# A change to a kernel

A Trainium2 kernel in Tile. Each change is traced through the code before it is run; then its result is given, and at the end why.

## The reference

~~~python
import math
import jax, jax.numpy as jnp
from jax import lax
import numpy as np
D_MODEL = 2048
BATCH = 1
SEQ = 512
DEPTH = 1
EPS = 1e-6
MLA_HEADS = 8
QK_NOPE_DIM = 128
QK_ROPE_DIM = 64
V_HEAD_DIM = 128
QK_HEAD_DIM = QK_NOPE_DIM + QK_ROPE_DIM
Q_LORA_RANK = 512
KV_LORA_RANK = 512
MLA_WIDTH = MLA_HEADS * V_HEAD_DIM
CONV_GROUPS = 8
CONV_GROUP_DIM = 128
CONV_WIDTH = CONV_GROUPS * CONV_GROUP_DIM
MIX_WIDTH = MLA_WIDTH + CONV_WIDTH
CONV_KERNEL = 3
ROPE_THETA = 10000.0
Q_BLOCK = 128
IN_SPLITS = (Q_LORA_RANK, KV_LORA_RANK, QK_ROPE_DIM, CONV_WIDTH, CONV_WIDTH, CONV_WIDTH)
IN_WIDTH = sum(IN_SPLITS)
D_FF = 5632
kernel_name = "hymba_mla_shortconv_convffn_encoder_block"
def rmsnorm(x, g):
    xf = x.astype(jnp.float32)
    y = xf * lax.rsqrt(jnp.mean(xf * xf, axis=-1, keepdims=True) + EPS)
    return (y * g.astype(jnp.float32)).astype(x.dtype)
def conv3_centred(h, w):
    hp = jnp.pad(h, ((0, 0), (1, 1), (0, 0)))
    return hp[:, :-2] * w[0] + hp[:, 1:-1] * w[1] + hp[:, 2:] * w[2]
def rope_tables(seq, dim, dtype):
    pos = jnp.arange(seq, dtype=jnp.float32)
    inv_freq = 1.0 / (ROPE_THETA ** (jnp.arange(0, dim, 2, dtype=jnp.float32) / dim))
    ang = pos[:, None] * inv_freq[None, :]
    return jnp.cos(ang).astype(dtype), jnp.sin(ang).astype(dtype)
def apply_rope(x, cos, sin):
    half = x.shape[-1] // 2
    x1, x2 = x[..., :half], x[..., half:]
    c = cos[None, :, None, :]
    s = sin[None, :, None, :]
    return jnp.concatenate([x1 * c - x2 * s, x1 * s + x2 * c], axis=-1)
def dense_bidirectional_attention(q, k, v):
    b, s, h, dqk = q.shape
    dv = v.shape[-1]
    nb = s // Q_BLOCK
    scale = 1.0 / math.sqrt(dqk)
    qb = q.reshape(b, nb, Q_BLOCK, h, dqk).transpose(1, 0, 2, 3, 4)
    def one_block(q_blk):
        scores = jnp.einsum('bqhd,bkhd->bhqk', q_blk, k).astype(jnp.float32) * scale
        probs = jax.nn.softmax(scores, axis=-1).astype(v.dtype)
        return jnp.einsum('bhqk,bkhd->bqhd', probs, v)
    out = lax.map(one_block, qb)
    return out.transpose(1, 0, 2, 3, 4).reshape(b, s, h, dv)
def setup_inputs(seed: int = 0) -> dict:
    key = jax.random.key(seed)
    ks = jax.random.split(key, 20)
    f32 = jnp.float32
    def w(k, shape, fan_in):
        return jax.random.normal(k, shape, f32) * (fan_in ** -0.5)
    def gain(k, shape):
        return 1.0 + 0.02 * jax.random.normal(k, shape, f32)
    L = DEPTH
    return {
        "x": jax.random.normal(ks[0], (BATCH, SEQ, D_MODEL), f32),
        "attn_norm_g": gain(ks[1], (L, D_MODEL)),
        "w_in": w(ks[2], (L, D_MODEL, IN_WIDTH), D_MODEL),
        "q_a_norm_g": gain(ks[3], (L, Q_LORA_RANK)),
        "kv_a_norm_g": gain(ks[4], (L, KV_LORA_RANK)),
        "w_q_b": w(ks[5], (L, Q_LORA_RANK, MLA_HEADS * QK_HEAD_DIM), Q_LORA_RANK),
        "w_kv_b": w(ks[6], (L, KV_LORA_RANK, MLA_HEADS * (QK_NOPE_DIM + V_HEAD_DIM)), KV_LORA_RANK),
        "sc_conv_w": w(ks[7], (L, CONV_KERNEL, CONV_WIDTH), CONV_KERNEL),
        "out_norm_attn_g": gain(ks[8], (L, MLA_WIDTH)),
        "out_norm_conv_g": gain(ks[9], (L, CONV_WIDTH)),
        "w_o": w(ks[10], (L, MIX_WIDTH, D_MODEL), MIX_WIDTH),
        "ffn_norm_g": gain(ks[11], (L, D_MODEL)),
        "w_ffn_up": w(ks[12], (L, D_MODEL, 2 * D_FF), D_MODEL),
        "ffn_conv_w": w(ks[13], (L, CONV_KERNEL, 2 * D_FF), CONV_KERNEL),
        "ffn_conv_b": 0.01 * jax.random.normal(ks[14], (L, 2 * D_FF), f32),
        "w_ffn_down": w(ks[15], (L, D_FF, D_MODEL), D_FF),
        "final_norm_g": gain(ks[16], (D_MODEL,)),
    }
def reference(x, attn_norm_g, w_in, q_a_norm_g, kv_a_norm_g, w_q_b, w_kv_b,
              sc_conv_w, out_norm_attn_g, out_norm_conv_g, w_o, ffn_norm_g,
              w_ffn_up, ffn_conv_w, ffn_conv_b, w_ffn_down, final_norm_g):
    b, s, _ = x.shape
    cos, sin = rope_tables(s, QK_ROPE_DIM, x.dtype)
    split_points = list(np.cumsum(IN_SPLITS)[:-1])
    for l in range(DEPTH):
        h = rmsnorm(x, attn_norm_g[l])
        z = h @ w_in[l]
        c_q, c_kv, k_rope, gate_b, gate_c, sc_h = jnp.split(z, split_points, axis=-1)
        q = (rmsnorm(c_q, q_a_norm_g[l]) @ w_q_b[l]).reshape(b, s, MLA_HEADS, QK_HEAD_DIM)
        q = jnp.concatenate([q[..., :QK_NOPE_DIM], apply_rope(q[..., QK_NOPE_DIM:], cos, sin)], axis=-1)
        kv = (rmsnorm(c_kv, kv_a_norm_g[l]) @ w_kv_b[l]).reshape(b, s, MLA_HEADS, QK_NOPE_DIM + V_HEAD_DIM)
        k_nope, v = kv[..., :QK_NOPE_DIM], kv[..., QK_NOPE_DIM:]
        k_pe = apply_rope(k_rope[:, :, None, :], cos, sin)
        k = jnp.concatenate([k_nope, jnp.broadcast_to(k_pe, (b, s, MLA_HEADS, QK_ROPE_DIM))], axis=-1)
        attn = dense_bidirectional_attention(q, k, v).reshape(b, s, MLA_WIDTH)
        y_conv = gate_b * conv3_centred(gate_c * sc_h, sc_conv_w[l])
        merged = jnp.concatenate([rmsnorm(attn, out_norm_attn_g[l]),
                                  rmsnorm(y_conv, out_norm_conv_g[l])], axis=-1)
        x = x + merged @ w_o[l]
        h = rmsnorm(x, ffn_norm_g[l])
        u = conv3_centred(h @ w_ffn_up[l], ffn_conv_w[l]) + ffn_conv_b[l]
        g, val = u[..., :D_FF], u[..., D_FF:]
        x = x + (jax.nn.silu(g) * val) @ w_ffn_down[l]
    return rmsnorm(x, final_norm_g)
_first_inputs = setup_inputs
def setup_inputs(seed=0):
    import zlib
    import numpy as np
    out = dict(_first_inputs(seed))
    spreads = {}
    factors = {'q_a_norm_g': 5.785,
     'kv_a_norm_g': 3.702,
     'out_norm_attn_g': 5.523,
     'out_norm_conv_g': 5.283,
     'ffn_norm_g': 5.075,
     'ffn_conv_b': 8.0,
     'final_norm_g': 2.907}
    for name, (base, spread) in spreads.items():
        noise = np.random.default_rng([zlib.crc32(name.encode()), seed]).standard_normal(out[name].shape)
        drawn = base * np.exp(spread * noise) if base else spread * noise
        out[name] = __import__('jax').numpy.asarray(drawn.astype(out[name].dtype))
    for name, factor in factors.items():
        out[name] = (out[name] * factor).astype(out[name].dtype)
    return out
_narrow_inputs = setup_inputs
def setup_inputs(seed=0):
    out = dict(_narrow_inputs(seed))
    wider = {'out_norm_attn_g': 3.41, 'out_norm_conv_g': 3.41, 'ffn_conv_b': 3.01, 'final_norm_g': 3.26}
    for name, times in wider.items():
        mean = out[name].mean()
        out[name] = (mean + times * (out[name] - mean)).astype(out[name].dtype)
    return out
_drawn_inputs = setup_inputs
def setup_inputs(seed=0):
    import zlib
    import numpy as np
    out = dict(_drawn_inputs(seed))
    spreads = {}
    factors = {}
    for name, (base, spread) in spreads.items():
        noise = np.random.default_rng([zlib.crc32(name.encode()), seed]).standard_normal(out[name].shape)
        drawn = base * np.exp(spread * noise) if base else spread * noise
        out[name] = __import__('jax').numpy.asarray(drawn.astype(out[name].dtype))
    for name, factor in factors.items():
        out[name] = (out[name] * factor).astype(out[name].dtype)
    return out
~~~

## The kernel

This version passes the check below. Parts that the changes do not touch are left out, as marked.

~~~python
from contextlib import ExitStack
import numpy as np
import concourse.bass as bass
import concourse.tile as tile
from concourse import bass_isa, mybir
from concourse._compat import with_exitstack
from concourse.masks import make_identity
F32 = mybir.dt.float32
F32R = mybir.dt.float32r
AF = mybir.ActivationFunctionType
ALU = mybir.AluOpType
P = 128
T = 512
TB = T // P
D = 2048
KD = D // P
H = 8
NOPE = 128
ROPE = 64
DV = 128
RANK = 512
KR = RANK // P
CW = 1024
KC = CW // P
FF = 5632
NF = FF // P
EPS = 1e-6
SCALE = float(1.0 / np.sqrt(np.float32(NOPE + ROPE)))
UW = 1024
NT = 80
NPLAIN = 4
AHEAD = 4
HT = T // 2
FILL = 3
WARM = 8
CHUNKS = [8, 8, 8, 8, 8, 4]
_VEC = {}
_n = 0
for _name, _w in (("q_g", KR), ("kv_g", KR), ("sc_w", 3 * KC), ("oa_g", KC), ("oc_g", KC),
                  ("ffn_g", KD), ("fin_g", KD), ("ff_w", 3 * 2 * NF), ("ff_b", 2 * NF)):
    _VEC[_name] = _n
    _n += _w
NVEC = _n
def unit_list():
    u = []
    u += [("lat", g, i) for g in range(2) for i in range(8)]
    u += [("kr",)]
    u += [("conv", i, s, j) for i in range(KC) for s in "chb" for j in range(2)]
    u += [("v", p) for p in range(H // 2)]
    u += [("qr", q) for q in range(H // 4)]
    u += [("qk", h) for h in range(H)]
    u += [("oa", n) for n in range(KD)]
    u += [("oc", n) for n in range(KD)]
    f0 = 0
    for c, w in enumerate(CHUNKS):
        for f in range(f0, f0 + w):
            for s in range(2):
                u += [("up", s, f, j) for j in range(2)]
        if c < len(CHUNKS) - 2:
            u += [("down", c, n) for n in range(KD)]
        f0 += w
    c = len(CHUNKS) - 2
    u += [("down", c, n) for n in range(KD)]
    u += [("last", n) for n in range(KD // 2)]
    return u
UNITS = unit_list()
UIDX = {k: i for i, k in enumerate(UNITS)}
def pack_weights(w_in, w_q_b, w_kv_b, w_o, w_up, w_down):
    wall = np.empty((len(UNITS), P, UW), np.float32)
    def kblock(w, k0, nk, cols):
        return w[k0 * P:(k0 + nk) * P][:, cols].reshape(nk, P, -1).transpose(1, 0, 2).reshape(P, -1)
    r0 = 2 * RANK
    z0 = r0 + ROPE
    conv0 = {"b": z0, "c": z0 + CW, "h": z0 + 2 * CW}
    qd = NOPE + ROPE
    starts = np.concatenate([[0], np.cumsum(CHUNKS)])
    for i, u in enumerate(UNITS):
        k = u[0]
        if k == "lat":
            wall[i] = kblock(w_in, 2 * u[2], 2, slice(u[1] * RANK, (u[1] + 1) * RANK))
        elif k == "kr":
            wall[i] = kblock(w_in, 0, KD, slice(r0, z0))
        elif k == "conv":
            c = conv0[u[2]] + u[1] * P
            wall[i] = kblock(w_in, 8 * u[3], 8, slice(c, c + P))
        elif k == "qr":
            for j in range(2):
                h = 4 * u[1] + 2 * j
                cols = np.concatenate([np.arange(h * qd + NOPE, (h + 1) * qd), np.arange((h + 1) * qd + NOPE, (h + 2) * qd)])
                wall[i][:, j * RANK:(j + 1) * RANK] = kblock(w_q_b, 0, KR, cols)
        elif k == "qk":
            h = u[1]
            wall[i][:, :RANK] = kblock(w_q_b, 0, KR, slice(h * qd, h * qd + NOPE))
            wall[i][:, RANK:] = kblock(w_kv_b, 0, KR, slice(h * (NOPE + DV), h * (NOPE + DV) + NOPE))
        elif k == "v":
            cols = np.concatenate([np.arange(h * (NOPE + DV) + NOPE, (h + 1) * (NOPE + DV)) for h in range(2 * u[1], 2 * u[1] + 2)])
            wall[i] = kblock(w_kv_b, 0, KR, cols)
        elif k == "oa":
            wall[i] = kblock(w_o, 0, 8, slice(u[1] * P, (u[1] + 1) * P))
        elif k == "oc":
            wall[i] = kblock(w_o, 8, 8, slice(u[1] * P, (u[1] + 1) * P))
        elif k == "up":
            c = u[1] * FF + u[2] * P
            wall[i] = w_up[:, c:c + P].reshape(8, 2, P, P)[:, u[3]].transpose(1, 0, 2).reshape(P, UW)
        elif k == "down":
            wall[i] = kblock(w_down, int(starts[u[1]]), 8, slice(u[2] * P, (u[2] + 1) * P))
        elif k == "last":
            for j in range(2):
                n = 2 * u[1] + j
                wall[i][:, j * RANK:(j + 1) * RANK] = kblock(w_down, int(starts[-2]), 4, slice(n * P, (n + 1) * P))
    return wall
class Item:
    def __init__(self, pe, key=None, part=slice(0, UW), posts=(), source=None):
        self.pe, self.key, self.part, self.posts, self.source = pe, key, part, list(posts), source
@with_exitstack
def encoder_block(ctx: ExitStack, tc: tile.TileContext, gx, wall, vecs, rot, out):
    nc = tc.nc
    cpool = ctx.enter_context(tc.tile_pool(name="cpool", bufs=1))
    tp = ctx.enter_context(tc.tile_pool(name="tp", bufs=NT))
    sp = ctx.enter_context(tc.tile_pool(name="sp", bufs=2))
    wraw = ctx.enter_context(tc.tile_pool(name="wraw", bufs=8))
    wsp = ctx.enter_context(tc.tile_pool(name="wsp", bufs=3))
    dram = ctx.enter_context(tc.tile_pool(name="dram", bufs=1, space=bass.MemoryType.DRAM))
    psum = ctx.enter_context(tc.tile_pool(name="psum", bufs=8, space=bass.MemoryType.PSUM))
    def tile_r():
        return tp.tile([P, T], F32R, tag="t", name="t")
    def pair():
        return tile_r(), tile_r()
    def ztile():
        return tp.tile([P, T], F32, tag="t", name="t")
    def ltile():
        return tp.tile([P, T], F32, tag="t", name="l")
    def ptile():
        return psum.tile([P, T], F32, tag="ps", name="ps")
    ones = cpool.tile([P, P], F32, name="ones")
    nc.gpsimd.memset(ones, 1.0)
    ident = cpool.tile([P, P], F32, name="ident")
    make_identity(nc, ident)
    first = cpool.tile([P, KD + T], F32, name="first")
    ga = first[:, :KD]
    vec = cpool.tile([P, NVEC], F32, name="vec")
    nvec = cpool.tile([P, 3 * NF], F32, name="nvec")
    cs = []
    warm = ptile()
    for _ in range(WARM):
        nc.tensor.matmul(warm[:, :P], lhsT=ones, rhs=ones, start=True, stop=True)
    def tables():
        nc.sync.dma_start(vec, vecs)
        taps = vec[:, _VEC["ff_w"]:_VEC["ff_b"]].rearrange("p (i f) -> p i f", i=3)[:, :, NF:]
        nc.vector.tensor_scalar(out=nvec.rearrange("p (i f) -> p i f", i=3), in0=taps, scalar1=-1.0, scalar2=None, op0=ALU.mult)
        for i in range(2):
            cs.append(ztile())
            nc.sync.dma_start(cs[i], rot[:, i, :])
    def x_dram(k):
        return gx[:, KD + k * T:KD + (k + 1) * T]
    def col(name, i):
        c = _VEC[name] + i
        return vec[:, c:c + 1]
    def tt(o, a, b, op, eng=None):
        (eng or nc.vector).tensor_tensor(out=o, in0=a, in1=b, op=op)
    def split(dst, src, eng=None):
        nc.scalar.copy(out=dst[0], in_=src)
        tt(dst[1], src, dst[0].bitcast(F32), ALU.subtract, eng)
    def split_scaled(dst, src, g):
        nc.scalar.activation(dst[0], src, AF.Copy, scale=g)
        nc.vector.scalar_tensor_tensor(out=dst[1], in0=src, scalar=g, in1=dst[0].bitcast(F32),
                                       op0=ALU.mult, op1=ALU.subtract)
    def mm(ps, w, x, start, stop):
        nc.tensor.matmul(ps, lhsT=w, rhs=x, start=start, stop=stop)
    def mm3(ps, w, s, x, start, stop, wide=slice(None)):
        mm(ps, w[0][:, s], x[0][:, wide], start, False)
        mm(ps, w[0][:, s], x[1][:, wide], False, False)
        mm(ps, w[1][:, s], x[0][:, wide], False, stop)
    def load_unit(key, part=slice(0, UW)):
        n = part.stop - part.start
        raw = wraw.tile([P, UW], F32, tag="raw", name="raw")[:, :n]
        if key == ("lat", 0, 0):
            for j in range(2):
                s = slice(j * RANK, (j + 1) * RANK)
                nc.sync.dma_start(raw[:, s], wall[UIDX[key], :, s])
        else:
            nc.sync.dma_start(raw, wall[UIDX[key], :, part])
        return raw
    def split_unit(key, part, raw):
        n = part.stop - part.start
        hi = wsp.tile([P, UW], F32R, tag="hi", name="hi")
        lo = wsp.tile([P, UW], F32R, tag="lo", name="lo")
        if key[0] == "kr":
            r = raw.rearrange("p (k c) -> p k c", c=ROPE)
            w = [z.rearrange("p (k c) -> p k c", c=P) for z in (hi, lo)]
            for j in range(2):
                split((w[j][:, :, :ROPE], w[j][:, :, ROPE:]), r[:, 8 * j:8 * j + 8, :])
            return w
        if key == ("lat", 0, 0):
            for j in range(2):
                s = slice(j * RANK, (j + 1) * RANK)
                if j:
                    x_in(1)
                split((hi[:, s], lo[:, s]), raw[:, s])
            return hi, lo
        split((hi[:, :n], lo[:, :n]), raw)
        return hi, lo
    def run(items, between):
        todo = [i for i, it in enumerate(items) if it.key is not None or it.source is not None]
        raws, ready, due = [], {}, {}
        loaded = nsplit = 0
        def load():
            nonlocal loaded
            if loaded < len(todo):
                it = items[todo[loaded]]
                raws.append(it.source[0]() if it.source else load_unit(it.key, it.part))
                for f in between.get(loaded, ()):
                    f()
                loaded += 1
        for _ in range(3):
            load()
        for i, it in enumerate(items):
            while raws and len(ready) < (3 if items[todo[nsplit]].source else 2):
                j = todo[nsplit]
                raw = raws.pop(0)
                ready[j] = items[j].source[1]() if items[j].source else split_unit(items[j].key, items[j].part, raw)
                nsplit += 1
                while loaded < min(len(todo), nsplit + (AHEAD if items[todo[min(loaded, len(todo) - 1)]].source else 3)):
# ... lines 224 to 235 left out
    items = []
    def add(pe, key=None, part=slice(0, UW), posts=()):
        it = Item(pe, key, part, posts)
        items.append(it)
        return it
    class Squares:
        def __init__(self, n=T):
            self.n, self.acc, self.more = n, None, []
        def add(self, src, eng=None):
            if self.acc is None:
                self.acc = ztile()[:, :self.n]
                nc.scalar.activation(self.acc, src, AF.Square)
                return
            sq = ztile()[:, :self.n]
            nc.scalar.activation(sq, src, AF.Square)
            tt(self.acc, self.acc, sq, ALU.add, eng)
        def add_late(self, src):
            sq = ztile()[:, :self.n]
            nc.scalar.activation(sq, src, AF.Square)
            self.more.append(sq)
    class Rstd:
        def __init__(self, sq, width, nb=TB):
            self.sq, self.width, self.nb = sq, width, nb
        def sums(self, _):
            self.ps = ptile()[:, :self.nb]
            parts = [self.sq.acc, *self.sq.more]
            for b in range(self.nb):
                for i, a in enumerate(parts):
                    mm(self.ps[:, b:b + 1], a[:, b * P:(b + 1) * P], ones[:, 0:1], i == 0, i == len(parts) - 1)
        def chain(self):
            nb = self.nb
            v = sp.tile([P, 5, TB], F32, tag="st", name="st")
# ... lines 268 to 277 left out
        def spread(self, _):
            self.ps2 = ptile()[:, :self.nb * P]
            mm(self.ps2, ones, self.dg, True, True)
        def take(self):
            self.r = ztile()[:, :self.nb * P]
            nc.scalar.copy(out=self.r, in_=self.ps2)
    def stats_sums(r):
        add(r.sums, posts=[(1, r.chain)])
    def stats_spread(r, posts=()):
        add(r.spread, posts=[(1, r.take), *posts])
    sq1 = Squares()
    h, xs = [], []
    def x_load(*ks):
        for k in ks:
            xs.append(ltile() if k else first[:, KD:])
            if k:
                nc.sync.dma_start(xs[k], x_dram(k))
            else:
                nc.sync.dma_start(first, gx[:, :KD + T])
# ... lines 297 to 309 left out
    def lat_pe(g, i):
        def pe(w):
            for kk in range(2):
                k = 2 * i + kk
                for j in range(KR):
                    if k == 0:
                        ps_lat[g, j] = ptile()
                    mm3(ps_lat[g, j], w, slice(kk * RANK + j * P, kk * RANK + (j + 1) * P), h[k], k == 0, k == KD - 1)
        return pe
    def lat_raw(g, js):
        for j in js:
            c = craw[g, j] = ztile()
            tt(c, ps_lat[g, j], r1.r, ALU.mult)
            sq_lat[g].add(c)
    def lat_norm(g, js):
        for j in js:
            c = craw[g, j]
            tt(c, c, rlat[g].r, ALU.mult)
            lat[g, j] = pair()
            split_scaled(lat[g, j], c, col("q_g" if g == 0 else "kv_g", j))
    lo64, hi64 = slice(0, ROPE), slice(ROPE, P)
    kr = {}
    def kr_pe(w):
        kr["ps"] = ptile()
        for k in range(KD):
            for e in range(2):
                mm(kr["ps"], w[k // 8][:, k % 8, :], h[k][e], k == 0 and e == 0, k == KD - 1 and e == 1)
# ... lines 337 to 345 left out
    def kr_sum():
        t = ztile()
        nc.scalar.copy(out=t[lo64, :], in_=kr["ps"][hi64, :])
        tt(t[lo64, :], kr["ps"][lo64, :], t[lo64, :], ALU.add)
        tt(t[lo64, :], t[lo64, :], r1.r[lo64, :], ALU.mult)
        kr["t"] = t
    def kr_rope():
        kr["q"] = rope(kr["t"][lo64, :], ROPE)
    def kr_split():
        kr["k"] = pair()
        split([z[lo64, :] for z in kr["k"]], kr["q"])
        for z in kr["k"]:
            nc.scalar.copy(out=z[hi64, :], in_=z[lo64, :].bitcast(F32))
    def conv3(o, p, w, bias=None):
        if bias is None:
            nc.scalar.activation(o, p, AF.Copy, scale=w[1])
        else:
            nc.scalar.activation(o, p, AF.Identity, bias=bias, scale=w[1])
        nc.vector.scalar_tensor_tensor(out=o[:, 1:], in0=p[:, :T - 1], scalar=w[0], in1=o[:, 1:], op0=ALU.mult, op1=ALU.add)
        nc.vector.scalar_tensor_tensor(out=o[:, :T - 1], in0=p[:, 1:], scalar=w[2], in1=o[:, :T - 1], op0=ALU.mult, op1=ALU.add)
    sq_y = Squares()
    ys = []
    def proj16(keys, act, posts, alternate=False):
        hold = {}
        def pe(j):
            def f(w):
                if j == 0:
                    hold["ps"] = ptile()
                for k in range(8):
                    a = act[2 * k + j if alternate else 8 * j + k]
                    mm3(hold["ps"], w, slice(k * P, (k + 1) * P), a, j == 0 and k == 0, j == 1 and k == 7)
            return f
        return [Item(pe(0), keys[0]), Item(pe(1), keys[1], posts=[(lag, lambda f=f: f(hold["ps"])) for lag, f in posts])]
# ... lines 379 to 381 left out
            def c(ps, z=z):
                z["c"] = ztile()
                tt(z["c"], ps, r1.r, ALU.mult)
            def hh(ps, z=z):
                z["h"] = ztile()
                tt(z["h"], ps, r1.r, ALU.mult)
                tt(z["h"], z["h"], z["c"], ALU.mult)
            def cv(ps, z=z, i=i):
                conv3(z["c"], z["h"], [col("sc_w", t * KC + i) for t in range(3)])
            def b(ps, z=z):
                y = ltile()
                tt(y, ps, r1.r, ALU.mult)
                tt(y, y, z["c"], ALU.mult)
                sq_y.add(y)
                ys.append(y)
# ... lines 397 to 399 left out
    def fill(n):
        for _ in range(n):
            it = next(conv, None)
            if it is not None:
                items.append(it)
    ats, sq_a = [], Squares()
    v, qr, qk, pr = {}, {}, {}, {}
    def values(p):
        W = 2 * DV
        pss = []
        def pe(w):
            for tb in range(TB):
                if tb % 2 == 0:
                    pss.append(ptile())
                o = pss[-1][:, (tb % 2) * W:(tb % 2 + 1) * W]
                for k in range(KR):
                    s = slice(k * W, (k + 1) * W)
                    a, b = (z[:, tb * P:(tb + 1) * P] for z in lat[1, k])
                    mm(o, a, w[0][:, s], k == 0, False)
                    mm(o, a, w[1][:, s], False, False)
                    mm(o, b, w[0][:, s], False, k == KR - 1)
        def post():
            for t2 in range(TB // 2):
                v[p, t2] = pair()
                split(v[p, t2], pss[t2])
        add(pe, ("v", p), posts=[(1, post)])
    def proj4(w, o, g):
        ps = ptile()
        for k in range(KR):
            mm3(ps, w, slice(o + k * P, o + (k + 1) * P), lat[g, k], k == 0, k == KR - 1)
        return ps
    def rope_queries(p):
        z = {}
        def pe(w):
            z["ps"] = proj4(w, 0, 0)
        def rotate():
            z["q"] = rope(z["ps"], P)
# ... lines 437 to 451 left out
        def pe(w):
            for g in range(2):
                z.append(proj4(w, g * RANK, g))
        def post():
            qk[hd] = pair(), pair()
            for g in range(2):
                split(qk[hd][g], z[g])
        add(pe, ("qk", hd), posts=[(1, post)])
    def scores(hd):
        z = {}
        ss = []
        def pe(_):
            ql, kl = qk[hd]
            for kb in range(TB):
                ps = ptile()
                s = slice(kb * P, (kb + 1) * P)
                mm3(ps, kl, s, ql, True, False)
                mm(ps, kr["k"][0][:, s], qr[hd], False, False)
                mm(ps, kr["k"][1][:, s], qr[hd], False, True)
                ss.append(ps)
# ... lines 472 to 478 left out
        def exps():
            z["e"] = [ztile() for _ in range(TB)]
            for kb in range(TB):
                tt(z["e"][kb], ss[kb], z["m"], ALU.subtract)
            for e in z["e"]:
                nc.scalar.activation(e, e, AF.Exp, scale=SCALE)
        def parts():
            for kb in range(TB):
                pr[hd, kb] = pair()
                split(pr[hd, kb], z["e"][kb])
            for kb in range(1, TB):
                tt(z["e"][0], z["e"][0], z["e"][kb], ALU.add, nc.gpsimd)
        def total():
            pr[hd, TB] = ztile()
            nc.gpsimd.partition_all_reduce(pr[hd, TB], z["e"][0], P, bass_isa.ReduceOp.add)
        add(pe, posts=[(1, maxima), (3, exps), (4, parts), (5, total)])
    def attend(hd):
        z = {}
        def pe(_):
            pv = z["pv"] = ptile()
            for kb in range(TB):
                o = (kb % 2) * 2 * DV + (hd % 2) * DV
                mm3(pv, v[hd // 2, kb // 2], slice(o, o + DV), pr[hd, kb], kb == 0, kb == TB - 1)
        def post():
            ri = ztile()
            nc.vector.reciprocal(ri, pr[hd, TB])
            a = ltile()
            tt(a, z["pv"], ri, ALU.mult)
            sq_a.add(a)
            ats.append(a)
        add(pe, posts=[(1, post)])
    x_load(0)
    x_in(0)
    for i in range(8):
# ... lines 513 to 515 left out
        if i == 6:
            stats_spread(r1)
    for i, ks in enumerate(((2, 3, 4), (5, 6, 7), (8, 9, 10), (11, 12, 13), (14, 15))):
        items[i].posts += [(0, lambda k=k: x_in(k)) for k in ks]
    for i in range(8):
        it = add(lat_pe(1, i), ("lat", 1, i))
# ... lines 522 to 539 left out
    for hd in range(H):
        if hd + 1 < H:
            queries_keys(hd + 1)
        fill(1)
        if hd % 2 == 0 and hd:
            values(hd // 2)
        if hd % 2 == 1 and hd + 1 < H:
            rope_queries(hd // 2 + 1)
        fill(FILL - 1 if hd + 1 < H else 4)
        attend(hd)
        if hd + 1 < H:
# ... lines 551 to 553 left out
    def split_all(dst, src, name, ks):
        for k in ks:
            dst.append(pair())
            split_scaled(dst[k], src[k], col(name, k))
    fill(2)
    stats_sums(ra)
    fill(1)
    stats_spread(ra, [(1 + k, lambda k=k: split_all(al, ats, "oa_g", [k])) for k in range(KC)])
    fill(6 * KC)
    def proj8(key, act, posts):
        z = {}
        def pe(w):
            z["ps"] = ptile()
            a = act()
            for k in range(8):
                mm3(z["ps"], w, slice(k * P, (k + 1) * P), a[k], k == 0, k == 7)
        add(pe, key, posts=[(lag, lambda f=f: f(z["ps"])) for lag, f in posts])
    xr, h2 = [], []
    for n in range(KD):
        def post(ps, n=n):
            x, t = ztile(), ztile()
            nc.sync.dma_start(x, x_dram(n))
            tt(t, ps, ra.r, ALU.mult)
            xr.append(ltile())
            tt(xr[n], x, t, ALU.add)
        proj8(("oa", n), lambda: al, [(1, post)])
        if n == 2:
            stats_sums(rc)
        if n == 4:
            stats_spread(rc, [(1 + k, lambda k=k: split_all(yl, ys, "oc_g", [k])) for k in range(KC)])
    for n in range(KD):
        def post(ps, n=n):
            t = ztile()
            tt(t, ps, rc.r, ALU.mult)
            tt(xr[n], xr[n], t, ALU.add)
            rx.sq.add(xr[n])
            h2.append(pair())
            split_scaled(h2[n], xr[n], col("ffn_g", n))
            save(("xr", n), [xr[n]])
        proj8(("oc", n), lambda: yl, [(1, post)])
    def half(t, i):
        return t[:, i * HT:(i + 1) * HT]
    saved = {}
    def save(name, src):
        saved[name] = [(dram.tile([P, T], F32, name=f"{name[0]}{name[1]}_{i}"), t.dtype) for i, t in enumerate(src)]
        for (o, _), t in zip(saved[name], src):
            nc.gpsimd.dma_start(o, t.bitcast(F32))
    def restore(name):
        ts = [tp.tile([P, T], dt, tag="t", name="t") for _, dt in saved[name]]
        for o, (d, _) in zip(ts, saved[name]):
            nc.sync.dma_start(o.bitcast(F32), d)
        return ts
    def conv_up(u, t, s, f):
        c = s * NF + f
        taps = [nvec[:, i * NF + f:i * NF + f + 1] for i in range(3)] if s else [col("ff_w", i * 2 * NF + c) for i in range(3)]
        conv3(u, t, taps, col("ff_b", c))
        if s == 0:
            nc.scalar.activation(u, u, AF.Silu)
    def gated(us, f):
        tt(us[1], us[0], us[1], ALU.mult)
        a = pair()
        split(a, us[1])
        save(("act", f), a)
    def up_plain(f, by_half):
        us, its = [None, None], []
        for s in range(2):
            def conv(ps, s=s):
                t = ztile()
                us[s] = ztile()
                if s == 0:
                    tt(t, ps, rx.r, ALU.mult)
                else:
                    nc.vector.scalar_tensor_tensor(out=t, in0=ps, scalar=-1.0, in1=rx.r, op0=ALU.mult, op1=ALU.mult)
                conv_up(us[s], t, s, f)
            lag = 5 if (f, s) == (0, 0) else 1
            its.append(proj16([("up", s, f, j) for j in range(2)], h2, [(lag, conv)] + [(lag + 1, lambda ps: gated(us, f))] * s, True))
        return its
    operands = []
    def make_operands(i):
        (a,), (b,) = restore(("xr", 2 * i)), restore(("xr", 2 * i + 1))
        for k, t in ((2 * i, a), (2 * i + 1, b)):
            nc.vector.scalar_tensor_tensor(out=t, in0=t, scalar=col("ffn_g", k), in1=rx.r, op0=ALU.mult, op1=ALU.mult)
        u, v = ztile(), ztile()
        tt(half(u, 0), half(a, 0), half(a, 1), ALU.subtract)
        tt(half(u, 1), half(b, 1), half(a, 1), ALU.subtract)
        nc.vector.scalar_tensor_tensor(out=half(v, 0), in0=half(a, 0), scalar=-1.0, in1=half(u, 1), op0=ALU.mult, op1=ALU.subtract)
        nc.vector.scalar_tensor_tensor(out=half(v, 1), in0=half(v, 0), scalar=-1.0, in1=half(b, 0), op0=ALU.mult, op1=ALU.subtract)
        one = tile_r()
        split((half(one, 0), half(one, 1)), half(a, 0))
        got = {1: (half(one, 0), half(one, 1))}
        for src, names in ((u, (5, 7)), (v, (6, 4)), (b, (2, 3))):
            p = pair()
            split(p, src)
            for j, q in enumerate(names):
                got[q] = half(p[0], j), half(p[1], j)
        operands.append(got)
    banks = []
    def mark():
        for _ in range(2):
            banks.append(ptile()[:, :HT])
            mm(banks[-1], h2[0][0][:, :P], h2[0][0][:, :HT], True, True)
    def product(ps, w, q, start):
        n = len(operands)
        for k in range(n):
            for i, (a, b) in enumerate(((0, 0), (0, 1), (1, 0))):
                nc.tensor.matmul(ps, lhsT=w[a][:, k * P:(k + 1) * P], rhs=operands[k][q][b], start=start and k == 0 and i == 0,
                                 stop=k == n - 1 and i == 2, skip_group_check=True)
    def seven(index, units, posts):
        z, raw = {}, {}
        bank = index % 2
        def load(*names):
            def f():
                for a in names:
                    raw[a] = load_unit(units[a])
            return f
        def parts(src):
            hi = wsp.tile([P, UW], F32R, tag="hi", name="hi")
            lo = wsp.tile([P, UW], F32R, tag="lo", name="lo")
            split((hi, lo), src)
            return hi, lo
        def first():
            raw["s"] = wraw.tile([P, UW], F32, tag="raw", name="raw")
            tt(raw["s"], raw["a11"], raw["a21"], ALU.add)
            nc.gpsimd.dma_start(raw["a21"], wall[UIDX[units["a22"]]], accum_op=ALU.add)
            return parts(raw["a11"])
        def plus(name):
            def f():
                tt(raw["s"], raw["s"], raw[name], ALU.add)
                return parts(raw["s"])
            return f
        def bank_of(name, new):
            if new:
                z[name] = ptile()[:, :HT]
            return z[name]
        def pe(name, q, start):
            def f(w):
                if name == "h":
                    z["h"] = banks[bank]
                product(bank_of(name, start), w, q, start)
            return f
        def seed():
            z["h"] = banks[bank]
            nc.scalar.copy(out=z["h"], in_=z["f"])
        def keep(name, src):
            def f():
                z[name] = ztile()[:, :HT]
                nc.scalar.copy(out=z[name], in_=z[src])
            return f
        def call(name, *args):
            return lambda: posts[name](*(z[a] for a in args))
        order = (("f", 1, True, load("a11", "a21"), first, [(1, seed)]),
                 ("g", 7, True, load("a22"), lambda: parts(raw["s"]), [(1, keep("s7", "g"))]),
                 ("h", 6, False, load("a12"), plus("a22"), [(1, keep("u2", "h"))]),
                 ("f", 2, False, load(), lambda: parts(raw["a12"]), [(1, call("c11", "f"))]),
                 ("h", 5, False, load(), lambda: parts(raw["a21"]), [(1, call("c22", "h", "s7"))]),
                 ("g", 4, False, load(), lambda: parts(raw["a22"]), [(1, call("c21", "g", "u2"))]),
                 ("h", 3, False, load(), plus("a12"), [(1, call("c12", "h"))]))
        return [Item(pe(b, q, start), posts=after, source=(before, make)) for b, q, start, before, make, after in order]
    def up_seven(f):
        tg, tv, us = [], [], [None, None]
        def c11(ps):
            tg.append(ztile())
            nc.scalar.copy(out=half(tg[0], 0), in_=ps)
        def c22(ps, other):
            tv.append(ztile())
            tt(half(tv[0], 1), ps, other, ALU.add)
        def c21(ps, other):
            tt(half(tv[0], 0), ps, other, ALU.add)
            us[1] = ztile()
            conv_up(us[1], tv[0], 1, f)
        def c12(ps):
            nc.scalar.copy(out=half(tg[0], 1), in_=ps)
            us[0] = ztile()
            conv_up(us[0], tg[0], 0, f)
        units = {f"a{s + 1}{j + 1}": ("up", s, f, j) for s in range(2) for j in range(2)}
        its = seven(f, units, {"c11": c11, "c22": c22, "c21": c21, "c12": c12})
        its[-1].posts.append((2, lambda: gated(us, f)))
        return its
    starts = [sum(CHUNKS[:i]) for i in range(len(CHUNKS))]
    last = len(CHUNKS) - 1
    plain = []
    for f in range(0, NPLAIN - 2):
        plain += [it for its in up_plain(f, False) for it in its]
    four = [it for f in range(NPLAIN - 2, NPLAIN) for it in up_plain(f, True)]
    plain += [its[j] for j in range(2) for its in four]
    plain.insert(2, Item(rx.sums, posts=[(1, rx.chain)]))
    plain.insert(4, Item(rx.spread, posts=[(1, rx.take)]))
    for i in range(KD // 2):
        plain[(6, 7, 8, 9, 10, 14, 15, 16)[i]].posts.append((0, lambda i=i: make_operands(i)))
    plain[-2].posts.append((0, mark))
    items.extend(plain)
    for f in range(NPLAIN, NF):
        items.extend(up_seven(f))
    acts = {}
    def fetch(fs):
        for f in fs:
            acts[f] = restore(("act", f))
    def down(c):
        for n in range(KD):
            proj8(("down", c, n), lambda: [acts[starts[c] + k] for k in range(8)],
                  [(1, lambda ps, n=n: tt(xr[n], ps, xr[n], ALU.add))])
    def fetch_xr(ns):
        for n in ns:
            (xr[n],) = restore(("xr", n))
    at = len(items) - 7
    items[at].posts.append((0, lambda: fetch(range(0, 2))))
    items[at + 4].posts.append((0, lambda: fetch(range(2, 6))))
    items[at + 5].posts.append((0, lambda: fetch(range(6, 8))))
    items[at + 5].posts.append((0, lambda: fetch_xr(range(4))))
    items[at + 6].posts.append((0, lambda: fetch_xr(range(4, KD))))
    for c in range(last):
        at = len(items)
        down(c)
        for f in range(CHUNKS[c + 1]):
            items[at + f].posts.append((0, lambda f=f, c=c: fetch([starts[c + 1] + f])))
    wl = []
    def last_weights(n):
        raw = load_unit(("last", n))
        for j in range(2):
            wl.append(pair())
            split(wl[-1], raw[:, j * RANK:(j + 1) * RANK])
    for n in range(KD // 2):
        items[-2 * (KD // 2 - n)].posts.append((0, lambda n=n: last_weights(n)))
    norms = []
    def last_half(half):
        tk = slice(half * HT, (half + 1) * HT)
        rz = Rstd(Squares(HT), D, HT // P)
        scaled, sums = [], []
        def store(i, r):
            o = scaled[i]
            tt(o, o, r.unsqueeze(1).broadcast_to([P, 2, HT]), ALU.mult)
            nc.sync.dma_start(out[:, 2 * i:2 * i + 2, tk], o)
        for n in range(KD):
            def pe(_, n=n):
                sums.append(ptile()[:, :HT])
                for k in range(4):
                    mm3(sums[n], wl[n], slice(k * P, (k + 1) * P), acts[starts[last] + k], k == 0, k == 3, tk)
            def post(n=n):
                x = xr[n][:, tk]
                tt(x, sums[n], x, ALU.add)
                if n < KD - 1:
                    rz.sq.add(x)
                else:
                    rz.sq.add_late(x)
            def scale(n=n):
                if n % 2 == 0:
                    scaled.append(ztile().rearrange("p (n t) -> p n t", n=2))
                nc.scalar.activation(scaled[n // 2][:, n % 2, :], xr[n][:, tk], AF.Copy, scale=col("fin_g", n))
            add(pe, posts=[(1, post), (2, scale)])
            if half == 1 and n == 2:
                stats_sums(norms[0][0])
            if half == 1 and n == 5:
                stats_spread(norms[0][0], [(1 + i, lambda i=i, z=norms[0]: z[1](i, z[0].r)) for i in range(KD // 2)])
        norms.append((rz, store))
    last_half(0)
    last_half(1)
    rz, store = norms[1]
    stats_sums(rz)
    add(rz.spread, posts=[(1, lambda i=i: store(i, rz.ps2)) for i in range(KD // 2)])
    run(items, {0: [lambda: x_load(1)], 1: [lambda: x_load(2, 3)], 2: [lambda: x_load(*range(4, 8))],
                3: [lambda: x_load(*range(8, 12))], 4: [lambda: x_load(*range(12, KD))], 7: [tables]})
def _rotary():
    inv = np.float32(1.0) / np.power(np.float32(10000.0), np.arange(0, ROPE, 2, dtype=np.float32) / np.float32(ROPE))
    ang = np.arange(T, dtype=np.float32)[None, :] * inv.astype(np.float32)[:, None]
    c, s = np.cos(ang).astype(np.float32), np.sin(ang).astype(np.float32)
    return np.ascontiguousarray(np.stack([np.concatenate([c, c, c, c]), np.concatenate([-s, s, -s, s])], axis=1))
def kernel(x, attn_norm_g, w_in, q_a_norm_g, kv_a_norm_g, w_q_b, w_kv_b, sc_conv_w, out_norm_attn_g, out_norm_conv_g,
           w_o, ffn_norm_g, w_ffn_up, ffn_conv_w, ffn_conv_b, w_ffn_down, final_norm_g):
    import concourse.bacc as bacc
    from concourse.bass_utils import run_bass_kernel_spmd
    a = {k: np.asarray(v) for k, v in locals().items() if k not in ("bacc", "run_bass_kernel_spmd")}
    def cols(v):
        return np.asarray(v).reshape(-1, P).T
    arrays = {
        "gx": np.ascontiguousarray(np.concatenate(
            [cols(a["attn_norm_g"]), a["x"][0].T.reshape(KD, P, T).transpose(1, 0, 2).reshape(P, KD * T)], axis=1)),
        "wall": pack_weights(a["w_in"][0], a["w_q_b"][0], a["w_kv_b"][0], a["w_o"][0], a["w_ffn_up"][0], a["w_ffn_down"][0]),
        "vecs": np.ascontiguousarray(np.concatenate([
            cols(a["q_a_norm_g"]), cols(a["kv_a_norm_g"]), cols(a["sc_conv_w"]),
# ... lines 833 to 835 left out
    }
    nc = bacc.Bacc("TRN2", target_bir_lowering=False, num_devices=1, dynamic_dma_scratch_size=1024)
    aps = [nc.dram_tensor(k, v.shape, mybir.dt.from_np(v.dtype), kind="ExternalInput").ap() for k, v in arrays.items()]
    aps.append(nc.dram_tensor("out", (P, KD, T), F32, kind="ExternalOutput").ap())
    with tile.TileContext(nc, schedule_with_timeline_sim=True) as tc:
        encoder_block(tc, *aps)
    r = run_bass_kernel_spmd(nc, [arrays], core_ids=[0])
    o = np.asarray(r.results[0]["out"])
    return np.ascontiguousarray(o.transpose(1, 0, 2).reshape(D, T).T)[None]
~~~

## The check

Each version is built for the chip and then run in the instruction-level simulator with its race detector on. The run must end, and the outputs must be finite and agree with the reference within bounds. A version can fail by a data race, a semaphore race, a deadlock, NaN or inf, wrong values, a read of memory that it has not written, or a refusal by the build. The simulator fills memory that was never written with NaN and refuses most reads of bytes that still belong to an earlier tile. Tile gives a tile its slot at its first write; tiles of one tag take their slots in the order in which the code first writes them, while other ready work may be reordered; a deadlock over slots is found when the kernel is built.

## Change 1, to the kernel above

~~~diff
--- before.py
+++ after.py
@@ -56,11 +56,8 @@
         for f in range(f0, f0 + w):
             for s in range(2):
                 u += [("up", s, f, j) for j in range(2)]
-        if c < len(CHUNKS) - 2:
-            u += [("down", c, n) for n in range(KD)]
         f0 += w
-    c = len(CHUNKS) - 2
-    u += [("down", c, n) for n in range(KD)]
+    u += [("ds", c, m, i, j) for c in range(len(CHUNKS) - 1) for m in range(KD // 4) for i in range(2) for j in range(2)]
     u += [("last", n) for n in range(KD // 2)]
     return u
 UNITS = unit_list()
@@ -102,8 +99,9 @@
         elif k == "up":
             c = u[1] * FF + u[2] * P
             wall[i] = w_up[:, c:c + P].reshape(8, 2, P, P)[:, u[3]].transpose(1, 0, 2).reshape(P, UW)
-        elif k == "down":
-            wall[i] = kblock(w_down, int(starts[u[1]]), 8, slice(u[2] * P, (u[2] + 1) * P))
+        elif k == "ds":
+            w = w_down[8 * P * u[1]:8 * P * (u[1] + 1)].reshape(4, 2, P, 4, 2, 2, P)[:, u[4], :, u[2], :, u[3]]
+            wall[i] = w.transpose(1, 2, 0, 3).reshape(P, UW)
         elif k == "last":
             for j in range(2):
                 n = 2 * u[1] + j
@@ -611,6 +609,9 @@
             nc.scalar.activation(u, u, AF.Silu)
     def gated(us, f):
         tt(us[1], us[0], us[1], ALU.mult)
+        if f < starts[last]:
+            save(("act", f), [us[1]])
+            return
         a = pair()
         split(a, us[1])
         save(("act", f), a)
@@ -629,10 +630,12 @@
             its.append(proj16([("up", s, f, j) for j in range(2)], h2, [(lag, conv)] + [(lag + 1, lambda ps: gated(us, f))] * s, True))
         return its
     operands = []
-    def make_operands(i):
+    def normed_operands(i):
         (a,), (b,) = restore(("xr", 2 * i)), restore(("xr", 2 * i + 1))
         for k, t in ((2 * i, a), (2 * i + 1, b)):
             nc.vector.scalar_tensor_tensor(out=t, in0=t, scalar=col("ffn_g", k), in1=rx.r, op0=ALU.mult, op1=ALU.mult)
+        operands.append(make_operands(a, b))
+    def make_operands(a, b):
         u, v = ztile(), ztile()
         tt(half(u, 0), half(a, 0), half(a, 1), ALU.subtract)
         tt(half(u, 1), half(b, 1), half(a, 1), ALU.subtract)
@@ -646,19 +649,21 @@
             split(p, src)
             for j, q in enumerate(names):
                 got[q] = half(p[0], j), half(p[1], j)
-        operands.append(got)
+        return got
     banks = []
     def mark():
         for _ in range(2):
-            banks.append(ptile()[:, :HT])
-            mm(banks[-1], h2[0][0][:, :P], h2[0][0][:, :HT], True, True)
-    def product(ps, w, q, start):
-        n = len(operands)
-        for k in range(n):
-            for i, (a, b) in enumerate(((0, 0), (0, 1), (1, 0))):
-                nc.tensor.matmul(ps, lhsT=w[a][:, k * P:(k + 1) * P], rhs=operands[k][q][b], start=start and k == 0 and i == 0,
-                                 stop=k == n - 1 and i == 2, skip_group_check=True)
-    def seven(index, units, posts):
+            banks.append(ptile())
+            mm(banks[-1], h2[0][0][:, :P], h2[0][0], True, True)
+    def product(ps, w, q, start, ops):
+        n = len(ops)
+        for e in range(UW // P // n):
+            for k in range(n):
+                c = (e * n + k) * P
+                for i, (a, b) in enumerate(((0, 0), (0, 1), (1, 0))):
+                    nc.tensor.matmul(half(ps, e), lhsT=w[a][:, c:c + P], rhs=ops[k][q][b], start=start and e == k == i == 0,
+                                     stop=k == n - 1 and i == 2, skip_group_check=True)
+    def seven(index, units, posts, ops, wide=HT, lean=False):
         z, raw = {}, {}
         bank = index % 2
         def load(*names):
@@ -676,6 +681,11 @@
             tt(raw["s"], raw["a11"], raw["a21"], ALU.add)
             nc.gpsimd.dma_start(raw["a21"], wall[UIDX[units["a22"]]], accum_op=ALU.add)
             return parts(raw["a11"])
+        def a12():
+            w = parts(raw["a12"])
+            if lean:
+                nc.gpsimd.dma_start(raw["s"], wall[UIDX[units["a12"]]], accum_op=ALU.add)
+            return w
         def plus(name):
             def f():
                 tt(raw["s"], raw["s"], raw[name], ALU.add)
@@ -683,16 +693,14 @@
             return f
         def bank_of(name, new):
             if new:
-                z[name] = ptile()[:, :HT]
+                z[name] = ptile()[:, :wide]
             return z[name]
         def pe(name, q, start):
             def f(w):
-                if name == "h":
-                    z["h"] = banks[bank]
-                product(bank_of(name, start), w, q, start)
+                product(bank_of(name, start), w, q, start, ops)
             return f
         def seed():
-            z["h"] = banks[bank]
+            z["h"] = banks[bank][:, :wide]
             nc.scalar.copy(out=z["h"], in_=z["f"])
         def keep(name, src):
             def f():
@@ -701,13 +709,14 @@
             return f
         def call(name, *args):
             return lambda: posts[name](*(z[a] for a in args))
+        kept, kept2 = [() if a in posts else (a,) for a in ("s7", "u2")]
         order = (("f", 1, True, load("a11", "a21"), first, [(1, seed)]),
-                 ("g", 7, True, load("a22"), lambda: parts(raw["s"]), [(1, keep("s7", "g"))]),
-                 ("h", 6, False, load("a12"), plus("a22"), [(1, keep("u2", "h"))]),
-                 ("f", 2, False, load(), lambda: parts(raw["a12"]), [(1, call("c11", "f"))]),
-                 ("h", 5, False, load(), lambda: parts(raw["a21"]), [(1, call("c22", "h", "s7"))]),
-                 ("g", 4, False, load(), lambda: parts(raw["a22"]), [(1, call("c21", "g", "u2"))]),
-                 ("h", 3, False, load(), plus("a12"), [(1, call("c12", "h"))]))
+                 ("g", 7, True, load("a22"), lambda: parts(raw["s"]), [(1, call("s7", "g") if "s7" in posts else keep("s7", "g"))]),
+                 ("h", 6, False, load("a12"), plus("a22"), [(1, call("u2", "h") if "u2" in posts else keep("u2", "h"))]),
+                 ("f", 2, False, load(), a12, [(1, call("c11", "f"))]),
+                 ("h", 5, False, load(), lambda: parts(raw["a21"]), [(1, call("c22", "h", *kept))]),
+                 ("g", 4, False, load(), lambda: parts(raw["a22"]), [(1, call("c21", "g", *kept2))]),
+                 ("h", 3, False, load(), (lambda: parts(raw["s"])) if lean else plus("a12"), [(1, call("c12", "h"))]))
         return [Item(pe(b, q, start), posts=after, source=(before, make)) for b, q, start, before, make, after in order]
     def up_seven(f):
         tg, tv, us = [], [], [None, None]
@@ -726,7 +735,7 @@
             us[0] = ztile()
             conv_up(us[0], tg[0], 0, f)
         units = {f"a{s + 1}{j + 1}": ("up", s, f, j) for s in range(2) for j in range(2)}
-        its = seven(f, units, {"c11": c11, "c22": c22, "c21": c21, "c12": c12})
+        its = seven(f, units, {"c11": c11, "c22": c22, "c21": c21, "c12": c12}, operands)
         its[-1].posts.append((2, lambda: gated(us, f)))
         return its
     starts = [sum(CHUNKS[:i]) for i in range(len(CHUNKS))]
@@ -739,33 +748,47 @@
     plain.insert(2, Item(rx.sums, posts=[(1, rx.chain)]))
     plain.insert(4, Item(rx.spread, posts=[(1, rx.take)]))
     for i in range(KD // 2):
-        plain[(6, 7, 8, 9, 10, 14, 15, 16)[i]].posts.append((0, lambda i=i: make_operands(i)))
+        plain[(6, 7, 8, 9, 10, 14, 15, 16)[i]].posts.append((0, lambda i=i: normed_operands(i)))
     plain[-2].posts.append((0, mark))
     items.extend(plain)
     for f in range(NPLAIN, NF):
         items.extend(up_seven(f))
-    acts = {}
-    def fetch(fs):
-        for f in fs:
-            acts[f] = restore(("act", f))
-    def down(c):
-        for n in range(KD):
-            proj8(("down", c, n), lambda: [acts[starts[c] + k] for k in range(8)],
-                  [(1, lambda ps, n=n: tt(xr[n], ps, xr[n], ALU.add))])
-    def fetch_xr(ns):
-        for n in ns:
-            (xr[n],) = restore(("xr", n))
+    acts, xt, sums = {}, {}, {}
+    def part_of(n, h):
+        return half(xt[n // 4, n % 2, h], n % 4 // 2)
+    def fetch_xr(m):
+        for a in range(2):
+            for h in range(2):
+                xt[m, a, h] = ztile()
+                for e in range(2):
+                    nc.sync.dma_start(half(xt[m, a, h], e), half(saved[("xr", 4 * m + 2 * e + a)][0][0], h))
+    def sums_of(c, i):
+        (a,), (b,) = (restore(("act", starts[c] + 2 * i + j)) for j in range(2))
+        sums.setdefault(c, []).append(make_operands(a, b))
+    def down_seven(c, m):
+        def onto(a, h, op):
+            def f(ps):
+                tt(xt[m, a, h], xt[m, a, h], ps, op)
+            return f
+        units = {f"a{i + 1}{j + 1}": ("ds", c, m, i, j) for i in range(2) for j in range(2)}
+        posts = {"s7": onto(1, 1, ALU.subtract), "u2": onto(1, 0, ALU.subtract), "c11": onto(0, 0, ALU.add),
+                 "c22": onto(1, 1, ALU.subtract), "c21": onto(1, 0, ALU.subtract), "c12": onto(0, 1, ALU.add)}
+        return seven(m, units, posts, sums.setdefault(c, []), T, True)
     at = len(items) - 7
-    items[at].posts.append((0, lambda: fetch(range(0, 2))))
-    items[at + 4].posts.append((0, lambda: fetch(range(2, 6))))
-    items[at + 5].posts.append((0, lambda: fetch(range(6, 8))))
-    items[at + 5].posts.append((0, lambda: fetch_xr(range(4))))
-    items[at + 6].posts.append((0, lambda: fetch_xr(range(4, KD))))
+    for i, j in enumerate((0, 2, 4, 5)):
+        items[at + j].posts.append((0, lambda i=i: sums_of(0, i)))
+    for m in range(KD // 4):
+        items[at + (5, 6, 6, 6)[m]].posts.append((0, lambda m=m: fetch_xr(m)))
     for c in range(last):
-        at = len(items)
-        down(c)
-        for f in range(CHUNKS[c + 1]):
-            items[at + f].posts.append((0, lambda f=f, c=c: fetch([starts[c + 1] + f])))
+        for m in range(KD // 4):
+            its = down_seven(c, m)
+            if c + 1 < last:
+                its[2].posts.append((0, lambda c=c, m=m: sums_of(c + 1, m)))
+            items.extend(its)
+    def fetch(f):
+        acts[f] = restore(("act", f))
+    for i in range(4):
+        items[-25 + 2 * i].posts.append((0, lambda i=i: fetch(starts[last] + i)))
     wl = []
     def last_weights(n):
         raw = load_unit(("last", n))
@@ -773,24 +796,24 @@
             wl.append(pair())
             split(wl[-1], raw[:, j * RANK:(j + 1) * RANK])
     for n in range(KD // 2):
-        items[-2 * (KD // 2 - n)].posts.append((0, lambda n=n: last_weights(n)))
+        items[-1 if n == KD // 2 - 1 else -15 + 2 * n].posts.append((0, lambda n=n: last_weights(n)))
     norms = []
-    def last_half(half):
-        tk = slice(half * HT, (half + 1) * HT)
+    def last_half(hf):
+        tk = slice(hf * HT, (hf + 1) * HT)
         rz = Rstd(Squares(HT), D, HT // P)
-        scaled, sums = [], []
+        scaled, out_ps = [], []
         def store(i, r):
             o = scaled[i]
             tt(o, o, r.unsqueeze(1).broadcast_to([P, 2, HT]), ALU.mult)
             nc.sync.dma_start(out[:, 2 * i:2 * i + 2, tk], o)
         for n in range(KD):
             def pe(_, n=n):
-                sums.append(ptile()[:, :HT])
+                out_ps.append(ptile()[:, :HT])
                 for k in range(4):
-                    mm3(sums[n], wl[n], slice(k * P, (k + 1) * P), acts[starts[last] + k], k == 0, k == 3, tk)
+                    mm3(out_ps[n], wl[n], slice(k * P, (k + 1) * P), acts[starts[last] + k], k == 0, k == 3, tk)
             def post(n=n):
-                x = xr[n][:, tk]
-                tt(x, sums[n], x, ALU.add)
+                x = part_of(n, hf)
+                tt(x, out_ps[n], x, ALU.add)
                 if n < KD - 1:
                     rz.sq.add(x)
                 else:
@@ -798,11 +821,11 @@
             def scale(n=n):
                 if n % 2 == 0:
                     scaled.append(ztile().rearrange("p (n t) -> p n t", n=2))
-                nc.scalar.activation(scaled[n // 2][:, n % 2, :], xr[n][:, tk], AF.Copy, scale=col("fin_g", n))
+                nc.scalar.activation(scaled[n // 2][:, n % 2, :], part_of(n, hf), AF.Copy, scale=col("fin_g", n))
             add(pe, posts=[(1, post), (2, scale)])
-            if half == 1 and n == 2:
+            if hf == 1 and n == 2:
                 stats_sums(norms[0][0])
-            if half == 1 and n == 5:
+            if hf == 1 and n == 5:
                 stats_spread(norms[0][0], [(1 + i, lambda i=i, z=norms[0]: z[1](i, z[0].r)) for i in range(KD // 2)])
         norms.append((rz, store))
     last_half(0)
~~~

### Trace

1. Hunks in order.
   - `unit_list`: 80 `("down", c, n)` units become 5·4·2·2 = 80 `("ds", c, m, i, j)` units, so `wall` keeps its size.
   - `pack_weights`: a new `ds` layout.
   - `gated`: for f < 40, one F32 tile is saved instead of a split pair.
   - `normed_operands`/`make_operands`: split in two, and the latter now returns `got`.
   - `mark`: the two seed banks become 512 columns wide.
   - `product`: gains an `e` loop and `ops`.
   - `seven`: gains `wide`, `lean`, an accumulating DMA into `raw["s"]`, and optional `s7`/`u2` posts.
   - Down phase: tiles `xt[m, a, h]`, `sums_of` and `down_seven`, on pool tag "t".
   - `fetch` and `last_weights` move; `last_half` reads `part_of`.

2. Weight layout. `w_down[1024 rows].reshape(4, 2, P, 4, 2, 2, P)[:, u[4], :, u[2], :, u[3]]` leaves (k, p, e, col). `transpose(1, 2, 0, 3)` gives column block e·4+k. The row block is 2k+j and the output block is 4m+2e+i. `product` with n = 4 has `UW // P // n` = 2 trips of e and `c = (e * n + k) * P`, the same order. For up, n = 8 and e has one trip, as before. `sums_of(c, i)` takes acts 8c+2i and 8c+2i+1, matching j = 0, 1. These agree.

3. Output mapping. `fetch_xr` puts half h of block 4m+2e+a at `half(xt[m, a, h], e)`. `part_of(n, h)` reads `xt[n // 4, n % 2, h]` at half `n % 4 // 2`. For n = 6 that is m = 1, a = 0, e = 1, and 4+2+0 = 6. The whole tile matches the [P, 512] result, where `half(ps, e)` holds block e.

4. Signs. The up path consumes c21 and c22 negated: `up_plain` scales by -1.0 and `nvec` holds negated taps. The down posts subtract for a = 1 and add for a = 0. c22 was h + s7; now g (after q7) and h (after q5) are each subtracted from `xt[m, 1, 1]`. c21 was g + u2; h (after q6) and g (after q4) are each subtracted from `xt[m, 1, 0]`. `kept` is empty there, so `f(ps)` gets one argument. The algebra holds.

5. PSUM bits. Does e = 1 need its own `start`? The flag is true only for `e == k == i == 0`. The Trainium skill says that a first matmul clears bits over the whole 2 KiB bank, and a later one overwrites where the bit is clear. So e = 1, k = 0, i = 0 writes columns 256–511 over clear bits, and the next adds. e = 1 starting later without a flag also leaves e = 0 intact. `skip_group_check=True` covers the missing group start.

6. The seeded bank. ScalarE writes do not set the bits, by the Trainium skill. `seed` copies 512 columns of f, and q6 must add to them. `mark` now issues `mm(banks[-1], h2[0][0][:, :P], h2[0][0], True, True)` over 512 columns, so all bits are set. Nothing starts in these two banks again, since `bank_of` starts only f and g. The removed `z["h"] = banks[bank]` in `pe` is replaced by `seed`, a lag-1 post of trip 0, whereas h first runs at trip 2. PSUM reads by the `onto` posts lie between h products, and Tile orders them by bank.

7. Accumulating DMA. s is a11+a21, then plus a22 at split 2, where `parts` reads it. `a12()` at split 3 adds a12 from `wall` into s, and `parts(raw["s"])` at split 6 reads it. Earlier writes and reads and the later read are all on one tile, so Tile gives the waits. It is issued from GpSimd, as accumulation requires, and is F32 to F32. `raw["a12"]` itself was already read by `parts`.

8. Raw slots (8). With three units split ahead and loads up to four further, a seven at position 0 holds a21, a22, a12, s = 4. At position 1 it holds a21, a22, s plus the next seven's a11, a21 = 5; at position 3, s plus four = 5. The `last_weights` load adds one, giving 6. The parts of `run` left out could shift this by one or two and still stay within 8.

9. Tag "t" slots (80), end of up. Operands hold 8·7 = 56. Item `at` finishes q1, freeing 8: 48. `sums_of(0, 0)` keeps 7 and uses 4 temporaries (a, b, u, v). At `at+2`: 48 + 14 + 4 temporaries, with s7 and u2 added about then, is 68, with some room for f = 42's leftovers. After q5 at `at+4`, 16 more go: 32 + 21 + 4 + about 4 = 61. At `at+6`: 28 sums + 16 xt + a few. If lag-0 posts ran before the product, `at+4` would give 48 + 21 + 4 + 3 = 76.

10. Slots, middle chunk. 16 xt + 28 current + 28 next + 4 temporaries = 76 at m = 3, even before q1's four tiles free. The lean posts write no new tiles, and acts for the last chunk are not yet fetched. It fits.

11. Slots, c = 4. 28 + 16 + fetches of 4 pairs = 52 at items -25 to -19. `last_weights` adds 4 at -15, -13, -11, -9: 68. At -7 and -5: 72 and 76 at most, less the 4 freed by q1. At -3, q5 frees 8; at -1, q4 has freed another 8. All 84 are never live at once. In `last_half`: 32 + 8 + 16 + 8 scaled + squares, about 68; half 0's xt tiles then go free.

12. Names before first read. `sums[c]` is the same list via `setdefault`, and holds four entries before chunk c's first product (its[2] of m = 0..3 of chunk c-1; the four `at` posts for c = 0). `acts[40..43]` are saved as pairs, since 40 is not < `starts[last]`, and fetched before `last_half`. `saved[("xr", n)]` is written in the oc phase. `restore` yields one tile for f < 40, matching `(a,), (b,)`. All `wl[0..15]` are made by item -1.

13. Legality. `tt(xt, xt, ps)` has one PSUM input. `product`'s matmul outputs are 256 columns, and `mark`'s are 512 fp32, one bank each. PSUM keeps two seed banks plus f and g per seven, with up to four of the latter, within 8.

14. Weighing. No fault was found. The riskiest new access is the unflagged second half of f and g together with the wide seed; it is closed by the bank-wide clear at `e == k == i == 0` and by `mark`'s full-width matmul. Slot pressure peaks near 76 of 80 and remains the main uncertainty, because lines of `run` are left out. Forecast: the version should pass.

Verdict before the run: it passes the check (chance of passing: 86 in 100).

### Result

The version passed the check. It also gave the right result on a Trainium2 chip.

## Why change 1 passed

A near version gave wrong values:

~~~text
output 0 (1, 512, 2048): relative error 4.706e-01 (under 2e-2 is asked for); farthest at (0, 108, 731): -10.318103790283203 for 5.295783042907715
~~~

From that version to this one:

~~~diff
--- before.py
+++ after.py
@@ -662,5 +662,5 @@
                 c = (e * n + k) * P
                 for i, (a, b) in enumerate(((0, 0), (0, 1), (1, 0))):
-                    nc.tensor.matmul(half(ps, e), lhsT=w[a][:, c:c + P], rhs=ops[k][q][b], start=start and k == 0 and i == 0,
+                    nc.tensor.matmul(half(ps, e), lhsT=w[a][:, c:c + P], rhs=ops[k][q][b], start=start and e == k == i == 0,
                                      stop=k == n - 1 and i == 2, skip_group_check=True)
     def seven(index, units, posts, ops, wide=HT, lean=False):
~~~

The place most likely to break was `product`'s new two-half loop, because two column halves now share one bank. The Trainium skill decides it: a flagged matmul clears the written bits of the whole 2 KiB bank on its quadrants, leaving the data. `start=start and e == k == i == 0` flags only the first of 24 matmuls. Columns 256–511 then find clear bits and overwrite, and the first half's bits survive.

The near version's `start and k == 0 and i == 0` also flags e = 1. Within q1 or q7 nothing is lost yet: both halves hold right sums, so `seed` and `s7` read correctly. The e = 0 bits are now clear, though. The next unflagged product, q2 on f or q4 on g, overwrites that half, so c11 loses q1 and c21 loses q7 there. Up units have one e trip and are unaffected.

The message fits. Feature 731 is in block 5 = 4·1 + 2·0 + 1, so m = 1, e = 0, a = 1. Token 108 is in half 0. That is the e = 0 half of `xt[1, 1, 0]`, which receives c21. The values are finite, as lost partial sums would give.

The seed banks are kept right by `mark`'s 512-column matmul; no run shows it without that.

The trace in hindsight. The forecast was right, for sound reasons. Step 5 decided it: it names the bank-wide clear and the single flag at `e == k == i == 0`, though it does not follow what a second flag would do to q2 and q4. Step 6 adds the full-width seed.

Recounted: 80 units; 8·7 = 56 operand tiles; 16 + 28 + 28 + 4 = 76 of 80 slots; at the end 84 tiles minus 4, 8 and 8 freed leaves 64.



Steps 8 to 11 lean on the order in `run`, partly left out; the pass settles their slot doubt and the raw-slot margin.

To carry over. When a PSUM tile is split into column halves that share a bank and later products add to it unflagged, check that only the bank's first matmul carries `start`: a second flag leaves the data but makes the next addition overwrite the other half.
